# Transformer block with differential attention, spatial gating and routed experts

A Trainium2 kernel in Tile, and a series of changes to it. Each change is traced through the code, then its result is given.

For 512 tokens of width 1024 the kernel runs eight heads of differential attention and a spatial gating path, joins them in two gated `branches`, projects and normalises the result, and sends it through 32 experts taken in pairs. Many products use float32r operands that `split` has cut into a high and a low half, and `mm3` adds three matmuls for each product. Weights pass through two `raw` slots and a rotation of `W` slots, and PSUM is shared by the tags "acc" and "w" with four banks each. Trailing work is placed with `later` into `steps`, and each `step()` between groups of matmuls issues one list of it. Tracked tile dependencies supply the semaphores, and `tc.manual_schedule()` blocks keep the order in which the code is written.

## The inputs

The reference program's inputs, by name, type and shape:

~~~text
x: float32 [1, 512, 1024]
w_in: float32 [1, 1024, 6144]
b_in: float32 [1, 6144]
sg_ln_g: float32 [1, 512]
sg_ln_b: float32 [1, 512]
sg_w: float32 [1, 8, 128, 128]
sg_b: float32 [1, 8, 128]
w_branch_a: float32 [1, 512, 1024]
lam_q1: float32 [1, 64]
lam_k1: float32 [1, 64]
lam_q2: float32 [1, 64]
lam_k2: float32 [1, 64]
subln_g: float32 [1, 128]
w_branch_b: float32 [1, 1024, 1024]
w_out: float32 [1, 1024, 1024]
ln1_g: float32 [1, 1024]
ln1_b: float32 [1, 1024]
w_group: float32 [1, 1024, 4]
b_group: float32 [1, 4]
w_expert: float32 [1, 1024, 32]
b_expert: float32 [1, 32]
w_gate: float32 [1, 32, 1024, 512]
w_up: float32 [1, 32, 1024, 512]
w_down: float32 [1, 32, 512, 1024]
ln2_g: float32 [1, 1024]
ln2_b: float32 [1, 1024]
~~~

## The kernel

This version passes the check below. Parts that the changes do not touch are left out, as marked.

~~~python
import math
from contextlib import ExitStack
import concourse.bass as bass
import concourse.tile as tile
from concourse import mybir
from concourse.bass import ds
from concourse._compat import with_exitstack
F32 = mybir.dt.float32
F32R = mybir.dt.float32r
BF = mybir.dt.bfloat16
F16 = mybir.dt.float16
I32 = mybir.dt.int32
U32 = mybir.dt.uint32
AF = mybir.ActivationFunctionType
OP = mybir.AluOpType
AX = mybir.AxisListType.X
PS = bass.MemoryType.PSUM
T = 512
D = 1024
NT = 4
HEADS = 8
E = 32
FF = 512
CAP = 64
ALPHA = 2.0 ** 0.25
LAM_INIT = 0.8 - 0.6 * math.exp(-0.3 * 0)
EPS = 1e-5
BIG = 1e30
OVERFLOW_AFTER = 12
HSCALE, WSCALE = 2.0 ** 10, 2.0 ** 14
SCRATCH = 1024
OFF_Q, OFF_K, OFF_VAL, OFF_GA, OFF_GB = 1024, 2048, 3072, 4096, 5120
def dram(ap, offset, dims):
    return bass.AP(tensor=ap.tensor, offset=ap.offset + offset, ap=dims)
@with_exitstack
def hybrid_block(ctx: ExitStack, tc: tile.TileContext, x, w_in, b_in, sg_ln_g, sg_ln_b, sg_w, sg_b,
# ... lines 37 to 41 left out
    V, S, G, P = nc.vector, nc.scalar, nc.gpsimd, nc.tensor
    psum = ctx.enter_context(tc.tile_pool(name="psum", bufs=1, space=PS))
    def bank(tag):
        return psum.tile([128, 512], F32, name="ps_" + tag, tag=tag, bufs=4)
    def dump(name, t):
        if name in dbg:
            nc.sync.dma_start(dbg[name], t)
    const = ctx.enter_context(tc.tile_pool(name="const", bufs=1, side="left"))
    ident = const.tile([128, 128], F32, name="ident")
# ... lines 51 to 53 left out
    eps_c = const.tile([128, 1], F32, name="eps_c")
    G.memset(eps_c, EPS)
    def bcast(pool, src, off, n, name, **kw):
        t = pool.tile([128, n], F32, name=name, **kw)
        G.dma_start(t, dram(src, off, [[0, 128], [1, n]]))
        return t
    RS = const.tile([128, NT, E], F32, name="RS")
    O1 = const.tile([128, NT, E], F32, name="O1")
    Wm = const.tile([128, NT, E], F32, name="Wm")
    def mkpool(stack, name, side):
        return stack.enter_context(tc.tile_pool(name=name, bufs=1, side=side, reuse_waits="tile"))
    big = mkpool(ctx, "big", "right")
    def slot(tag, dtype=F32, shape=(128, 4, 512)):
# ... lines 67 to 75 left out
        return pool.tile(list(shape), dtype, name="s" + tag, tag=tag)
    g1 = ExitStack()
    gp1 = mkpool(g1, "gp1", "left")
    def split(src, hi, lo):
        S.copy(hi, src)
        V.tensor_sub(lo, src, hi.bitcast(F32))
    wcount = [0]
    def wunit(parts, nsplit=3):
        return wsplit(wload(parts), nsplit)
    def wload(parts):
        raw = big.tile([128, 2, 512], F32, name="wraw", tag="raw", bufs=2)
        c = 0
        for src, row0, ld, col0, n in parts:
            nc.sync.dma_start(raw[:, :, c:c + n], dram(src, row0 * ld + col0, [[ld, 128], [128 * ld, 2], [1, n]]))
            c += n
        return raw
    def wsplit(raw, nsplit=3):
        w = slot(f"W{wcount[0] % nsplit}", F32R, [128, 2] + list(raw.shape[1:]))
        wcount[0] += 1
        split(raw, w[:, 0], w[:, 1])
        return w[:, 0], w[:, 1]
    def mm3(o, lh, ll, rh, rl, first, last):
        P.matmul(o, lhsT=lh, rhs=rh, start=first, stop=False)
        P.matmul(o, lhsT=lh, rhs=rl, start=False, stop=False)
        P.matmul(o, lhsT=ll, rhs=rh, start=False, stop=last)
    for i in range(2):
        big.tile([128, 2, 512], F32, name="wraw", tag="raw", bufs=2)
    W_ = [slot(f"W{i}", F32R) for i in range(3)]
    X = [slot(f"X{i}", F32R) for i in range(4)]
    O = [slot(f"O{i}") for i in range(4)]
    xT = [(X[d // 2][:, 2 * (d % 2)], X[d // 2][:, 2 * (d % 2) + 1]) for d in range(8)]
    oT = []
    def load_x(d):
        t = O[d // 4][:, d % 4].rearrange("p (t c) -> p t c", t=NT)
        nc.sync.dma_start(t, dram(x, d * 128, [[D, 128], [128 * D, NT], [1, 128]]))
        return t
    def transpose_x(d, xs):
        pt = bank("w")
        for t in range(NT):
            P.transpose(pt[:, t * 128:(t + 1) * 128], xs[:, t], ident)
        split(pt, *xT[d])
    uu = gp1.tile([128, NT, 512], F32, name="uu")
    vv = gp1.tile([128, NT, 512], F32, name="vv")
    strip = gp1.tile([128, 2, 32], F32, name="strip")
# ... lines 120 to 126 left out
    dist = qp.tile([128, 512], F32, name="dist")
# ... lines 128 to 130 left out
    aT = [(ap.tile([128, n], F32R, name=f"aTh{g}"), ap.tile([128, n], F32R, name=f"aTl{g}"))
# ... lines 132 to 134 left out
    brow = gp1.tile([49, 128], F32, name="brow")
    G.dma_start(brow[0:48, :], dram(b_in, 0, [[128, 48], [1, 128]]))
    G.dma_start(brow[48:49, :], subln_g)
    bcol = const.tile([128, 49], F32, name="bcol")
    sub8 = const.tile([128, 1], F32, name="sub8")
    def bias_columns():
        pb = bank("w")
        P.transpose(pb[:, :49], brow, ident[:49, :49])
        V.tensor_copy(bcol, pb[:, :49])
        V.tensor_scalar(sub8, bcol[:, 48:49], 1.0 - LAM_INIT, None, op0=OP.mult)
    lam = const.tile([128, 1], F32, name="lam")
    lbuf = ap.tile([128, 512], F32, name="lbuf", tag="e30")
# ... lines 147 to 149 left out
    def lambda_value():
        lscr, lsum, lexp = lbuf[:, 256:320], lbuf[:, 320:322], lbuf[:, 322:324]
        for i in range(2):
            V.scalar_tensor_tensor(lscr, lq[:, 2 * i], 1.0, lq[:, 2 * i + 1], op0=OP.mult, op1=OP.mult,
                                   accum_out=lsum[:, i:i + 1])
        S.activation(lexp, lsum, AF.Exp)
        V.tensor_scalar(lam, lexp[:, 0:1], lexp[:, 1:2], LAM_INIT, op0=OP.subtract, op1=OP.add)
# ... lines 157 to 164 left out
    def unit_load(i):
# ... lines 166 to 168 left out
        if isinstance(parts, int):
            u, k4 = divmod(parts, 8)
            uraw[i] = big.tile([128, 4, 256], F32, name="wraw", tag="raw", bufs=2)
# ... lines 172 to 175 left out
    steps = []
    def later(n, *fs):
        while len(steps) < n:
            steps.append([])
        steps[n - 1] += fs
    def step():
        if steps:
            for f in steps.pop(0):
                f()
    def unit_hi(i):
        w = slot(f"W{wcount[0] % 3}", F32R, [128, 2] + list(uraw[i].shape[1:]))
        wcount[0] += 1
        S.copy(w[:, 0], uraw[i])
        usplit[i] = w[:, 0], w[:, 1]
    def unit_lo(i):
        V.tensor_sub(usplit[i][1], uraw[i], usplit[i][0].bitcast(F32))
    def unit(i):
        if i + 1 < len(unit_list):
            unit_hi(i + 1)
            later(1, lambda: unit_lo(i + 1), lambda: unit_load(i + 3))
        return usplit[i]
    def project_qk(u):
        acc = [bank("acc") for _ in range(4)]
        xs = {}
        for k2 in range(4):
            i = 6 * u + k2
            if u == 0:
# ... lines 203 to 217 left out
                if k2 == 2:
                    bias_columns()
            hi, lo = unit(i)
            for c in range(4):
                for kk in range(2):
                    k = 2 * k2 + kk
                    cs = slice(c * 128, (c + 1) * 128)
                    mm3(acc[c], hi[:, kk, cs], lo[:, kk, cs], xT[k][0], xT[k][1], k == 0, k == 7)
                if k2 == 3:
                    take_qk(u, c, acc[c])
                step()
    qk = {}
    def take_qk(u, c, ps):
        h = 2 * u + c % 2
        if c < 2:
            qk[h] = [qp.tile([128, 2, T], F32R, name="QS", bufs=3), qp.tile([128, 2, T], F32R, name="K1", bufs=3),
                     qp.tile([128, T], F32R, name="kl", bufs=3)]
        QS, K1, kl = qk[h]
        hi = qp.tile([128, T], F32R, name="qh" if c < 2 else "kh", bufs=2)
        lo = qp.tile([128, T], F32R, name="ql", bufs=2) if c < 2 else kl
        b = bcol[:, 8 * (1 + c // 2) + h:8 * (1 + c // 2) + h + 1]
        S.activation(hi, ps, AF.Identity, bias=b)
        V.scalar_tensor_tensor(lo, ps, b, hi.bitcast(F32), op0=OP.add, op1=OP.subtract)
        if c < 2:
            moves = ((QS[0:64, 0], hi[0:64]), (QS[64:128, 0], lo[0:64]),
                     (QS[64:128, 1], hi[64:128]), (QS[0:64, 1], lo[64:128]))
        else:
            moves = ((K1[0:64, 0], hi[0:64]), (K1[64:128, 0], hi[0:64]),
                     (K1[0:64, 1], hi[64:128]), (K1[64:128, 1], hi[64:128]))
        for dst, src in moves:
            nc.sync.dma_start(dst.bitcast(F32), src.bitcast(F32))
    def project_v(u):
        vh = qp.tile([128, NT, 256], F32R, name="vh", bufs=2)
        vl = qp.tile([128, NT, 256], F32R, name="vl", bufs=2)
        bv = bcast(qp, b_in, OFF_VAL + u * 256, 256, "bval")
        raw = [bank("acc") for _ in range(2)]
        for k4 in range(2):
            hi, lo = unit(6 * u + 4 + k4)
            for t in range(NT):
                ts = slice(t * 128, (t + 1) * 128)
                o = raw[t // 2][:, (t % 2) * 256:(t % 2) * 256 + 256]
                for kk in range(4):
                    k = 4 * k4 + kk
                    st = k == 0 and t % 2 == 0
                    P.matmul(o, lhsT=xT[k][0][:, ts], rhs=hi[:, kk], start=st, stop=False, skip_group_check=True)
                    P.matmul(o, lhsT=xT[k][0][:, ts], rhs=lo[:, kk], start=False, stop=False, skip_group_check=True)
                    P.matmul(o, lhsT=xT[k][1][:, ts], rhs=hi[:, kk], start=False, stop=k == 7, skip_group_check=True)
                if k4 == 1 and t % 2:
                    t2 = t // 2
                    vf = qp.tile([128, 2, 256], F32, name="vf", bufs=1)
                    V.tensor_tensor(vf, raw[t2].rearrange("p (t c) -> p t c", t=2),
                                    bv[:, None, :].to_broadcast([128, 2, 256]), op=OP.add)
                    later(1, lambda vf=vf, d=slice(2 * t2, 2 * t2 + 2): split(vf, vh[:, d], vl[:, d]))
                step()
        return vh, vl
    biases = {}
    def head_bias(h):
        if h < HEADS:
            biases[h] = ap.tile([128, 512], F32, name="bias", tag="bias")
            G.tensor_scalar(biases[h], dist, -8.0 * 2.0 ** -(h + 1), None, op0=OP.mult)
    o32 = []
    def head_steps(base, h, QS, K1, kl, vh, vl, at_once=False):
        ee, small = {}, {}
        def begin():
            small.update({n: ap.tile([128, 8], F32, name=n, bufs=2) for n in ("nmx", "sm", "ra")})
        def scores(qt):
# ... lines 284 to 291 left out
            ee[qt] = [ap.tile([128, nk], F32, name=f"e{qt}{c}", tag=f"e{qt}{c}") for c in range(2)]
# ... lines 293 to 296 left out
        def exps(qt):
            for c in range(2):
                j = qt * 2 + c
                S.activation(ee[qt][c], ee[qt][c], AF.Exp, bias=small["nmx"][:, j:j + 1], scale=-1.0,
                             accum_out=small["sm"][:, j:j + 1])
        def weights(qt):
            j, ra = slice(qt * 2, qt * 2 + 2), small["ra"]
            V.reciprocal(ra[:, j], small["sm"][:, j])
            V.tensor_scalar(ra[:, qt * 2 + 1:qt * 2 + 2], ra[:, qt * 2 + 1:qt * 2 + 2], lam, -1.0, op0=OP.mult, op1=OP.mult)
        def scale(qt):
            ra = small["ra"]
            S.activation(ee[qt][1], ee[qt][1], AF.Copy, scale=ra[:, qt * 2 + 1:qt * 2 + 2])
        def differ(qt):
            ra = small["ra"]
            V.scalar_tensor_tensor(ee[qt][0], ee[qt][0], ra[:, qt * 2:qt * 2 + 1], ee[qt][1], op0=OP.mult, op1=OP.add)
# ... lines 312 to 320 left out
        def take(g):
            z = 128 if g == 2 else 0
            split(small[g], aT[g][0][:, z:], aT[g][1][:, z:])
        def values():
            small["po"] = po = bank("w")
            vs = slice((h % 2) * 128, (h % 2) * 128 + 128)
            plan = ((0, 0, 0, 512), (1, 1, 0, 384), (2, 2, 256, 256), (3, 2, 0, 256))
            for kt, g, c0, n in plan:
                for i, (l, r) in enumerate(((vh, 0), (vh, 1), (vl, 0))):
                    P.matmul(po[:, 512 - n:], lhsT=l[:, kt, vs], rhs=aT[g][r][:, c0:c0 + n],
                             start=kt == 0 and i == 0, stop=kt == 3 and i == 2)
        def finish_head():
            o32.append(O[2 + h // 4][:, h % 4])
            S.copy(o32[h], small["po"])
        f = lambda g, *a: lambda: g(*a)
        if at_once:
            begin()
# ... lines 338 to 352 left out
        for i, g in plan:
            later(base + i + 1, g)
    def mean_squares(o32):
        pm = bank("w")
        for r in range(2):
            sq = [ap.tile([128, T], F32, name="sq", tag=tag) for tag in ("e30", "e31", "bias", "sq")]
# ... lines 359 to 364 left out
    def sublayer_norm(o32, pm):
        hw = gp.tile([128, 2, HEADS, 128], F32, name="hw")
        hsel = gp.tile([128, HEADS, 128], F32R, name="hsel")
        rms = gp.tile([128, T], F32R, name="rms")
        rinv = gp.tile([128, 2, T], F32, name="rinv")
        low = gp.tile([128, 2], F32, name="low")
# ... lines 371 to 380 left out
        V.reciprocal(rinv[:, 0], rinv[:, 0])
        S.copy(rms, rinv[:, 0])
        S.activation(rinv[:, 1], rms.bitcast(F32), AF.Copy, scale=low[:, 0:1])
        V.scalar_tensor_tensor(rms, rinv[:, 0], low[:, 1:2], rinv[:, 1], op0=OP.mult, op1=OP.add)
        on = []
        for h in range(HEADS):
            pb = bank("w")
            P.matmul(pb, lhsT=hsel[:, h], rhs=rms, start=True, stop=True)
            on.append(gp.tile([128, T], F32, name="on", bufs=2))
            V.scalar_tensor_tensor(on[h], o32[h], sub8, pb, op0=OP.mult, op1=OP.mult)
            if h % 2:
                O[h // 2] = slot(f"O{h // 2}", F32R)
                for i in range(2):
                    oT.append((O[h // 2][:, 2 * i], O[h // 2][:, 2 * i + 1]))
                    split(on[h - 1 + i], *oT[-1])
    with tc.manual_schedule():
        head_bias(0)
# ... lines 398 to 407 left out
    def project_uv(part, dst, manual):
# ... lines 409 to 412 left out
        for k2 in range(4):
            hi, lo = unit(24 + 4 * (1 - part) + k2)
            for t in range(NT):
                ts = slice(t * 128, (t + 1) * 128)
                for kk in range(2):
                    k = 2 * k2 + kk
                    mm3(acc[t], xT[k][0][:, ts], xT[k][1][:, ts], hi[:, kk], lo[:, kk], k == 0, k == 7)
                step()
        for t in range(NT):
            V.tensor_tensor(dst[:, t], acc[t], buv, op=OP.add)
            S.activation(dst[:, t], dst[:, t], AF.Gelu)
    ms = []
    with tc.manual_schedule():
        project_uv(1, vv, True)
        while steps:
            step()
    head_steps(0, 7, *qk.pop(7), vh, vl, True)
    project_uv(0, uu, False)
# ... lines 431 to 434 left out
    Z = [slot(f"Z{i}", F32R) for i in range(2)]
# ... lines 436 to 446 left out
    bsr = gp.tile([8, 128], F32, name="bsr")
# ... lines 448 to 450 left out
    bs = gp.tile([128, 8], F32, name="bs")
    V.tensor_copy(bs, pb[:, :8])
    wsr = gp.tile([128, 8, 128], F32, name="wsr")
# ... lines 454 to 456 left out
    for g in range(2):
# ... lines 458 to 460 left out
        th = gp.tile([128, 4, 128], F32R, name=f"wsh{g}")
        tl = gp.tile([128, 4, 128], F32R, name=f"wsl{g}")
        split(pt.rearrange("p (a b) -> p a b", a=4), th, tl)
        wsT.append((th, tl))
    vvh = gp.tile([128, NT, 512], F32R, name="vvh")
    vvl = gp.tile([128, NT, 512], F32R, name="vvl")
    def norm_stats(pool, src, nchunk, name):
        st = pool.tile([128, nchunk, 6], F32, name=name + "st", bufs=2)
        for i in range(nchunk):
            V.bn_stats(st[:, i], src[:, i * 512:(i + 1) * 512])
        return norm_finish(pool, st, name)
    def norm_finish(pool, st, name):
        mv = pool.tile([128, 2], F32, name=name + "mv", bufs=2)
        V.bn_aggr(mv, st)
        rstd = pool.tile([128, 1], F32, name=name + "rstd", bufs=2)
        S.activation(rstd, mv[:, 1:2], AF.Sqrt, bias=eps_c)
        V.reciprocal(rstd, rstd)
        return mv[:, 0:1], rstd
    for t in range(NT):
        mean, rstd = norm_stats(gp, vv[:, t], 1, "sg")
        V.scalar_tensor_tensor(vv[:, t], vv[:, t], mean, sgg, op0=OP.subtract, op1=OP.mult)
        V.scalar_tensor_tensor(vv[:, t], vv[:, t], rstd, sgb, op0=OP.mult, op1=OP.add)
        split(vv[:, t], vvh[:, t], vvl[:, t])
    for g in range(8):
        pm = bank("w")
# ... lines 486 to 489 left out
    for f in range(4):
        pt = bank("w")
        for t in range(NT):
            P.transpose(pt[:, t * 128:(t + 1) * 128], vv[:, t, f * 128:(f + 1) * 128], ident)
        split(pt, *zT[f])
    if "zT" in dbg:
        for f in range(4):
# ... lines 497 to 502 left out
    h = [hp.tile([128, D], F32, name=f"h{t}") for t in range(NT)]
    sTp = mkpool(ctx, "sTp", "left")
    S_ = [slot(f"S{i}", F32R) for i in range(4)]
    sT = [(S_[f // 2][:, 2 * (f % 2)], S_[f // 2][:, 2 * (f % 2) + 1]) for f in range(8)]
    slot("E1")
    slot("E2")
# ... lines 509 to 514 left out
    def big4(i, name, shape=(128, 2, T)):
        return (rp1 if i else rp0).tile(list(shape), F32, name=name, tag=f"t{i}")
    big4(0, "part")
    LA = rq.tile([128, NT, 40], F32, name="LA")
    M8 = rq.tile([128, NT, 2, 8], F32, name="M8")
    wb = rq.tile([128, NT, E], F32, name="wb")
    gx = rq.tile([128, NT, 8], F32, name="gx")
    gw = rq.tile([128, 3, NT], F32, name="gw")
# ... lines 523 to 525 left out
    NP = E // 2
    order = [(p, c) for p in range(NP - 2) for c in range(12)]
    for cs in ((0, 8), (8, 10), (10, 12)):
        order += [(p, c) for p in (NP - 2, NP - 1) for c in range(*cs)]
    where = {pc: i for i, pc in enumerate(order)}
    def chunk_load(dst, i, kk):
        p, c = order[i]
# ... lines 533 to 546 left out
    def halves(tag):
        if tag not in held:
            if tag == "raw":
                held[tag] = [big.tile([128, 2, 512], F32, name="craw", tag="raw", bufs=2) for _ in range(2)]
            else:
                c = slot(tag, F32, (128, 2, 2, 512))
                held[tag] = [c[:, kk] for kk in range(2)]
        return held[tag]
    def load_chunks(i0, i1):
        for i in range(i0, min(i1, 12 * (E // 2))):
            if i not in chunks:
                chunks[i] = halves(ring[i % len(ring)])
                for kk in range(2):
                    chunk_load(chunks[i][kk], i, kk)
    def chunk(p, r, j, k):
        return chunks[where[p, r + k // 2]][k % 2][:, j]
# ... lines 563 to 572 left out
    def front_load(i):
        if i < len(front):
            raws[i] = wload([front[i]])
            c = i - w_out0 + 8
            if 3 <= c < 13:
                load_chunks(c, c + 1)
    def front_split(i):
        if i < len(front):
            v = i - w_out0
            if v >= 5:
                ring.append(f"W{wcount[0] % 3}")
            if v == 7:
                ring.insert(-2, "raw")
            units[i] = wsplit(raws.pop(i))
    def front_unit(i):
        front_split(i + 2)
        front_load(i + 4)
        return units[i]
    desc = const.tile([128, 32], F32, name="desc")
    G.iota(desc, pattern=[[-1, 32]], base=32, channel_multiplier=0, allow_small_or_imprecise_dtypes=True)
    eid = const.tile([128, E], F32, name="eid")
    G.iota(eid, pattern=[[1, E]], base=0, channel_multiplier=0, allow_small_or_imprecise_dtypes=True)
    grp = const.tile([128, E], F32, name="grp")
    G.iota(grp.rearrange("p (g e) -> p g e", g=4), pattern=[[1, 4], [0, 8]], base=0, channel_multiplier=0,
           allow_small_or_imprecise_dtypes=True)
    io1 = const.tile([128, CAP], F32, name="io1")
    G.iota(io1, pattern=[[1, CAP]], base=1, channel_multiplier=0, allow_small_or_imprecise_dtypes=True)
    ones_b = const.tile([128, 128], BF, name="ones_b")
    G.memset(ones_b, 1.0)
    tri = const.tile([128, 128], BF, name="tri")
    G.affine_select(out=tri, in_=ones_b, pattern=[[1, 128]], compare_op=OP.is_gt, fill=0.0, base=0,
                    channel_multiplier=-1)
    sel = const.tile([128, NT, E], BF, name="sel")
    identb = const.tile([128, 128], F16, name="identb")
    V.tensor_copy(identb, ident)
    aux = const.tile([128, NT, E // 2, 8], F16, name="aux")
    for t in range(NT):
        G.memset(aux[:, t, :, 1], float(128 * t))
    G.iota(aux[:, :, :, 0], pattern=[[0, NT], [0, E // 2]], base=1, channel_multiplier=1,
           allow_small_or_imprecise_dtypes=True)
    wr = rz.tile([128, 8, 100], F32, name="wr")
    G.memset(wr, 0.0)
    nc.sync.dma_start(wr[:, :, 32:36], dram(w_group, 0, [[4, 128], [512, 8], [1, 4]]))
    nc.sync.dma_start(wr[:, :, 0:32], dram(w_expert, 0, [[32, 128], [128 * 32, 8], [1, 32]]))
    tmp = big4(2, "tmp")[:, 0]
    gbr, ones_f, br = tmp[0:16, 0:128], tmp[:, 128:256], tmp[:, 256:292]
    G.dma_start(gbr[0:8], dram(ln1_g, 0, [[128, 8], [1, 128]]))
    G.dma_start(gbr[8:16], dram(ln1_b, 0, [[128, 8], [1, 128]]))
    G.dma_start(br[:, 32:36], dram(b_group, 0, [[0, 128], [1, 4]]))
    G.dma_start(br[:, 0:32], dram(b_expert, 0, [[0, 128], [1, 32]]))
    G.memset(ones_f, 1.0)
    rs_, rc_ = rq.tile([128, 36], F32, name="rs"), rq.tile([128, 36], F32, name="rc")
    gbc = const.tile([128, 3, 8], F32, name="gbc")
    def fold_router():
        pgb = bank("w")
        P.transpose(pgb[:, :16], gbr, ident[:16, :16])
        V.tensor_copy(gbc[:, 0], pgb[:, 0:8])
        V.tensor_scalar(gbc[:, 1], gbc[:, 0], 1.0 / HSCALE, None, op0=OP.mult)
        V.tensor_copy(gbc[:, 2], pgb[:, 8:16])
        V.tensor_tensor(wr[:, :, 64:100], wr[:, :, 0:36], gbc[:, 2, :, None].to_broadcast([128, 8, 36]), op=OP.mult)
        V.tensor_tensor(wr[:, :, 0:36], wr[:, :, 0:36], gbc[:, 0, :, None].to_broadcast([128, 8, 36]), op=OP.mult)
    def router_sums():
        psc = bank("w")
        for d in range(8):
            P.matmul(psc[:, :100], lhsT=ones_f, rhs=wr[:, d], start=d == 0, stop=d == 7)
        V.tensor_copy(rs_, psc[:, 0:36])
        V.tensor_add(rc_, psc[:, 64:100], br)
    def fm_product(us, rhs, tag, done=None, between={}):
        acc = [bank(tag) for _ in range(4)]
        for k2, u in enumerate(us):
            hi, lo = u if isinstance(u, tuple) else front_unit(u)
            for c in range(4):
                cs = slice(c * 128, (c + 1) * 128)
                for kk in range(2):
                    k = 2 * k2 + kk
                    mm3(acc[c], hi[:, kk, cs], lo[:, kk, cs], rhs[k][0], rhs[k][1], k == 0, k == len(rhs) - 1)
                if k2 == len(us) - 1 and done:
                    done(c, acc[c])
                if (k2, c) in between:
                    between[k2, c]()
                step()
        return acc
    def branches(n, between):
        part = [big4(c, f"part{c}") for c in range(2)]
        pc = [part[c // 2][:, c % 2] for c in range(4)]
        at = 11 * n
        def gate_b(c, ps):
            S.activation(pc[c], ps, AF.Sigmoid, bias=bcol[:, 40 + 4 * n + c:41 + 4 * n + c])
        def branch_b(c, ps):
            V.tensor_mul(pc[c], pc[c], ps)
        fm_product(range(at, at + 4) if n else gate_units + [units[0]], xT, "acc", gate_b)
        at += 4 if n else 1
        yield
        fm_product(range(at, at + 4), oT, "w", branch_b)
        prod = fm_product(range(at + 4, at + 6), zT, "acc", None, between)
        sgt = big4(2, "sg")
        def gate_a(c, ps):
            sg = sgt[:, c % 2]
            S.activation(sg, ps, AF.Sigmoid, bias=bcol[:, 32 + 4 * n + c:33 + 4 * n + c])
            V.tensor_mul(sg, sg, prod[c])
            hi, lo = sT[4 * n + c]
            G.tensor_add(pc[c], pc[c], sg)
            later(2, lambda: S.copy(hi, pc[c]))
            later(3, lambda: V.tensor_sub(lo, pc[c], hi.bitcast(F32)))
        fm_product(range(at + 6, at + 10), xT, "w", gate_a)
    front_load(0)
    front_split(0)
    front_load(1)
    front_load(2)
    first = branches(0, {(0, 1): fold_router, (1, 1): router_sums})
    next(first)
    front_split(1)
    front_load(3)
    front_split(2)
    front_load(4)
    with tc.manual_schedule():
        for _ in first:
            pass
        load_chunks(0, 3)
        for t in range(NT):
            nc.sync.dma_start(h[t], x[0, t * 128:(t + 1) * 128, :])
        for _ in branches(1, {}):
            pass
    st1 = [rq.tile([128, 2, 6], F32, name=f"st1{t}") for t in range(NT)]
    warm = const.tile([128, 1], F32, name="warm")
    lgb0 = mv.tile([128, 2, 512], F32, name="lgb0", tag="xh")
    lg = [lgb0[:, 0], mv.tile([128, 512], F32, name="lg1", tag="ohT")]
    lb = [lgb0[:, 1], mv.tile([128, 512], F32, name="lb1", tag="tok1")]
    for n in range(2):
        for v, src in ((lg[n], ln1_g), (lb[n], ln1_b)):
            G.dma_start(v, dram(src, n * 512, [[0, 128], [1, 512]]))
            G.tensor_scalar(v, v, ALPHA, None, op0=OP.mult)
    hT0, hTs = {}, {}
    def out_proj(acc, v, t):
        hi, lo = units[w_out0 + v]
        ts = slice(t * 128, (t + 1) * 128)
        for kk in range(2):
            k = 2 * (v % 4) + kk
            mm3(acc[t], sT[k][0][:, ts], sT[k][1][:, ts], hi[:, kk], lo[:, kk], k == 0, k == 7)
    def residual(acc, n, t):
        hn = h[t][:, n * 512:(n + 1) * 512]
        V.scalar_tensor_tensor(hn, hn, ALPHA, acc[t], op0=OP.mult, op1=OP.add)
    def stats(n, t):
        V.bn_stats(st1[t][:, n], h[t][:, n * 512:(n + 1) * 512])
    def transposes(n, t):
        pt = bank("acc")
# ... lines 719 to 722 left out
        hT = hTs[n, t // 2][:, t % 2]
        S.copy(hT, pt.rearrange("p (a b) -> p a b", a=4))
        return hT
    def norm_scalars(pool, st, name):
        mv = pool.tile([128, 2], F32, name=name + "mv", bufs=2)
        V.bn_aggr(mv, st)
        rstd = pool.tile([128, 1], F32, name=name + "rstd", bufs=2)
        S.activation(rstd, mv[:, 1:2], AF.Sqrt, bias=eps_c)
        V.reciprocal(rstd, rstd)
        nb = pool.tile([128, 1], F32, name=name + "nb", bufs=2)
        V.tensor_scalar(nb, mv[:, 0:1], rstd, -1.0, op0=OP.mult, op1=OP.mult)
        return rstd, nb
    def logits_mm(t, hT1):
        pl = bank("acc")
        for d in range(8):
            src = hT0[t] if d < 4 else hT1
            P.matmul(pl[:, :36], lhsT=src[:, d % 4], rhs=wr[:, d, 0:36], start=d == 0, stop=d == 7)
        return pl
    def choose(t, pl, rstd, u):
# ... lines 742 to 745 left out
        i8 = rq.tile([128, 2, 8], U32, name="i8", bufs=2)
        M = rq.tile([128, E], F32, name="M", bufs=2)
# ... lines 748 to 755 left out
    def rank_mm(t):
        pr = bank("acc")
        for s in range(t):
            P.matmul(pr[:, :E], lhsT=ones_b, rhs=sel[:, s], start=s == 0, stop=False)
        P.matmul(pr[:, :E], lhsT=tri, rhs=sel[:, t], start=t == 0, stop=True)
        return pr
    def rank(t, pr):
        V.scalar_tensor_tensor(RS[:, t], pr[:, :E], 1.0, sel[:, t], op0=OP.add, op1=OP.mult)
        V.tensor_tensor(oh0[:, t].rearrange("p (e s) -> p e s", e=2), io1[:, None, :].to_broadcast([128, 2, CAP]),
                        RS[:, t, 0:2, None].to_broadcast([128, 2, CAP]), op=OP.is_equal)
    def evacuate(pg, first=False):
        shape = (128, 8, 128)
        xe = big4(0, "xe", shape) if first else mv.tile(list(shape), F32, name="xe", tag="xh")
# ... lines 769 to 775 left out
        return xe
    def gather0_mm(pg, t):
        for d in range(8):
            P.matmul(pg[d // 4][:, (d % 4) * 128:(d % 4 + 1) * 128], lhsT=h[t][:, d * 128:(d + 1) * 128],
                     rhs=oh0[:, t], start=d % 4 == 0 and t == 0, stop=t == NT - 1,
                     skip_group_check=True)
    def gate_exps():
        V.tensor_tensor(gx[:, :, 0:4], LA[:, :, 32:36], M8[:, :, 0, 0:1].to_broadcast([128, NT, 4]), op=OP.subtract)
        V.tensor_sub(gx[:, :, 4:5], M8[:, :, 1, 1:2], M8[:, :, 1, 0:1])
        S.activation(gx[:, :, 0:5], gx[:, :, 0:5], AF.Exp)
        S.activation(warm, eps_c, AF.Silu)
    def gate_weights():
        gs, w1, w2 = [gw[:, i] for i in range(3)]
        V.tensor_reduce(gs, gx[:, :, 0:4], axis=AX, op=OP.add)
        ex = gx[:, :, 4]
        V.scalar_tensor_tensor(w1, ex, 1.0, gs, op0=OP.add, op1=OP.mult)
        V.reciprocal(w1, w1)
        V.tensor_mul(w2, w1, ex)
        V.tensor_sub(wb, sel, O1)
        V.tensor_mul(wb, wb, w2[:, :, None].to_broadcast([128, NT, E]))
        V.tensor_mul(O1, O1, w1[:, :, None].to_broadcast([128, NT, E]))
        V.tensor_add(Wm, O1, wb)
        flat = lambda v: v.rearrange("p t e -> p (t e)")
        ax = aux.rearrange("p t q j -> p (t q) j")[:, :, 2:8].rearrange("p q (e j) -> p q e j", j=3)
        wv, rv = [flat(v).rearrange("p (q e) -> p q e", e=2) for v in (Wm, wb)]
        V.tensor_scalar(ax[:, :, :, 0], wv, WSCALE, None, op0=OP.mult)
        V.scalar_tensor_tensor(rv, wv, WSCALE, ax[:, :, :, 0], op0=OP.mult, op1=OP.subtract)
        V.tensor_copy(ax[:, :, :, 1], rv)
        V.tensor_sub(ax[:, :, :, 2], rv, ax[:, :, :, 1])
    def norm1(t):
        rstd, nb = norm_scalars(rq, st1[t], "l1")
        u = rq.tile([128, 36], F32, name="u", bufs=2)
        V.scalar_tensor_tensor(u, rs_, nb, rc_, op0=OP.mult, op1=OP.add)
        S.activation(h[t], h[t], AF.Identity, bias=nb, scale=rstd)
        return rstd, u
    with tc.manual_schedule():
        S.activation(warm, eps_c, AF.Sqrt)
        acc0 = [bank("acc") for _ in range(NT)]
        for v in range(4):
            front_unit(w_out0 + v)
            for t in range(NT):
                out_proj(acc0, v, t)
                step()
        acc1 = [bank("w") for _ in range(NT)]
        front_split(w_out0 + 6)
        for t in range(NT):
            out_proj(acc1, 4, t)
            residual(acc0, 0, t)
            stats(0, t)
        front_split(w_out0 + 7)
        for t in range(NT):
            out_proj(acc1, 5, t)
            hT0[t] = transposes(0, t)
        load_chunks(13, 17)
        ready, hT1, pl = {}, {}, {}
        def half1(t):
            hT1[t] = transposes(1, t)
            ready[t] = norm1(t)
        def rank_of(t):
            rank(t, rank_mm(t))
        for t in range(NT):
            out_proj(acc1, 6, t)
            if t >= 1:
                half1(t - 1)
            out_proj(acc1, 7, t)
            if t >= 1:
                pl[t - 1] = logits_mm(t - 1, hT1[t - 1])
            residual(acc1, 1, t)
            stats(1, t)
            if t >= 1:
                if t == 2:
                    oh0 = rq.tile([128, NT, CAP * 2], F32, name="oh0")
                if t >= 2:
                    rank_of(t - 2)
                choose(t - 1, pl[t - 1], *ready[t - 1])
        load_chunks(17, 19)
        t = NT - 1
        pg = [bank("w"), bank("w")]
        half1(t)
        gather0_mm(pg, 0)
        pl[t] = logits_mm(t, hT1[t])
        rank_of(t - 1)
        choose(t, pl[t], *ready[t])
        gather0_mm(pg, 1)
        gather0_mm(pg, 2)
# ... lines 861 to 882 left out
    AHEAD = len(ring)
# ... lines 884 to 888 left out
    HS = [sTp.tile([128, 4, D], F16, name=f"hs{i}", tag=f"S{2 + i}") for i in range(2)]
    hs = {}
    y = h
    for tag in ("ohi", "olo"):
        mw.tile([128, 512], F32, name=tag, tag=tag)
    for i in range(2):
        mw.tile([128, NT, 2, CAP], F16, name="oh", tag="oh", bufs=2)
    def split_h(t):
        hs[t] = [HS[t // 2][:, 2 * (t % 2) + j] for j in range(2)]
        S.activation(hs[t][0], h[t], AF.Copy, scale=HSCALE)
        V.scalar_tensor_tensor(hs[t][1], h[t], HSCALE, hs[t][0], op0=OP.mult, op1=OP.subtract)
    def scale_h(eng, t, n):
        cs = slice(n * 512, (n + 1) * 512)
        eng.tensor_mul(y[t][:, cs], h[t][:, cs], lg[n])
        eng.tensor_add(y[t][:, cs], y[t][:, cs], lb[n])
    def one_hot(p):
        oh = mw.tile([128, NT, 2, CAP], F16, name="oh", tag="oh", bufs=2)
        V.tensor_tensor(oh, io1[:, None, None, :].to_broadcast([128, NT, 2, CAP]),
                        RS[:, :, 2 * p:2 * p + 2, None].to_broadcast([128, NT, 2, CAP]), op=OP.is_equal)
        return oh.rearrange("p t e s -> p t (e s)")
    def gather_mm(pg, ohf, d0, d1):
        for d in range(d0, d1):
            for t in range(NT):
                for j in range(2):
                    P.matmul(pg[d // 4][:, (d % 4) * 128:(d % 4 + 1) * 128], lhsT=hs[t][j][:, d * 128:(d + 1) * 128],
                             rhs=ohf[:, t], start=d % 4 == 0 and t == 0 and j == 0, stop=t == NT - 1 and j == 1,
                             skip_group_check=True)
    def slot_info(p, ohf, tag="w"):
# ... lines 917 to 919 left out
        tid = mw.tile([128, 1], F32, name="tid", bufs=2)
        ws = mw.tile([128, 1], F32, name="ws", bufs=2)
# ... lines 922 to 925 left out
    def token_hot(tid):
        ohT = mv.tile([128, T], F32R, name="ohT", tag="ohT")
        V.tensor_scalar(ohT, tok1, tid, None, op0=OP.is_equal)
        return ohT
    def glu(pg, pu, scale=1.0 / WSCALE):
        sl = mw.tile([128, FF], F32, name="sl", tag="olo")
        S.activation(sl, pg, AF.Silu)
        V.scalar_tensor_tensor(sl, sl, scale, pu, op0=OP.mult, op1=OP.mult)
        return sl
    def glu_transpose(sl, tag="w", hT=None):
        pt = bank(tag)
        for f in range(4):
            P.transpose(pt[:, f * 128:(f + 1) * 128], sl[:, f * 128:(f + 1) * 128], ident)
        if hT is None:
            hT = mv.tile([128, 4, 128], F32, name="hT", tag="xh")
        S.copy(hT, pt.rearrange("p (a b) -> p a b", a=4))
        return hT
    def down_mm(p, n, hT, ks=range(4), po=None):
# ... lines 944 to 951 left out
    def down(p, n, hT, ws):
        po = down_mm(p, n, hT)
        oh = mw.tile([128, 512], F32R, name="ohi", tag="ohi")
        ol = mw.tile([128, 512], F32R, name="olo", tag="olo")
        S.activation(oh, po, AF.Copy, scale=ws)
        V.scalar_tensor_tensor(ol, po, ws, oh.bitcast(F32), op0=OP.mult, op1=OP.subtract)
        return oh, ol
    def combine(p, n, ohT, oh, ol):
        pcs = [bank("w") for _ in range(NT)]
        for i, o in enumerate((oh, ol)):
            for t in range(NT):
                P.matmul(pcs[t], lhsT=ohT[:, t * 128:(t + 1) * 128], rhs=o, start=i == 0, stop=i == 1)
        for t in range(NT):
            yn = y[t][:, n * 512:(n + 1) * 512]
            V.tensor_add(yn, yn, pcs[t])
    def overflow():
        mx = nc.values_load(cnti[0:1, E:E + 1], min_val=0, max_val=T)
        with tc.If(mx > CAP):
            wov = O1
            V.scalar_tensor_tensor(wov, RS, float(CAP), Wm, op0=OP.is_gt, op1=OP.mult)
            ecur = mw.tile([128, 1], F32, name="ecur")
            V.memset(ecur, float(E + 1))
            with tc.For_i(0, E, 1) as e:
                V.tensor_scalar(ecur, ecur, -1.0, None, op0=OP.add)
                ce = nc.values_load(cnti[0:1, ds(e, 1)], min_val=0, max_val=T)
                with tc.If(ce > CAP):
                    for t in range(NT):
                        wc = mw.tile([128, 1], F32, name="wc")
                        scr = mw.tile([128, E], F32, name="oscr")
                        V.scalar_tensor_tensor(scr, desc, ecur, wov[:, t], op0=OP.is_equal, op1=OP.mult, accum_out=wc)
                        pgu = [bank("acc"), bank("acc")]
                        for d2 in range(2):
                            hx = mw.tile([128, 4, 128], F32, name="hx", tag="ohi")
# ... lines 985 to 994 left out
                            for i in range(4):
                                k = 4 * d2 + i
                                for src, o in ((w_gate, pgu[0]), (w_up, pgu[1])):
                                    for c in range(2):
                                        cs = slice(c * 256, (c + 1) * 256)
                                        w = mw.tile([128, 1, 256], F32, name="ow")
# ... lines 1001 to 1004 left out
                        aT = glu_transpose(glu(*pgu, 1.0), hT=mv.tile([128, 4, 128], F32, name="aT", tag="ohT"))
                        for n in range(2):
                            po = bank("acc")
                            for k in range(4):
                                for c in range(2):
                                    cs = slice(n * 512 + c * 256, n * 512 + (c + 1) * 256)
                                    w = mw.tile([128, 1, 256], F32, name="ow")
# ... lines 1012 to 1017 left out
    st2 = [mw.tile([128, 2, 6], F32, name=f"st2{t}") for t in range(NT)]
    cnti = const.tile([1, E + 1], I32, name="cnti")
    def counts():
        pn = bank("w")
        for t in range(NT):
            P.matmul(pn[:32, :E], lhsT=ones_b[:, :32], rhs=sel[:, t], start=t == 0, stop=t == NT - 1)
        V.tensor_copy(cnti[:, :E], pn[0:1, :E])
        V.tensor_reduce(cnti[:, E:E + 1], pn[0:1, :E], axis=AX, op=OP.max)
    warm2 = mw.tile([128, 1], F32, name="warm2")
    def ln2_params():
        l2 = halves(ring[12 * (E // 2) % len(ring)])
        for i, src in enumerate((ln2_g, ln2_b)):
            nc.sync.dma_start(l2[i], dram(src, 0, [[0, 128], [512, 2], [1, 512]]))
        return l2
    def y_banks():
        pc = [bank("w") for _ in range(NT)]
        return pc, lambda t: P.matmul(pc[t], lhsT=ident, rhs=y[t][:, 512:], start=True, stop=False,
                                      skip_group_check=True)
    def pair(p, gu, ohf, nxt):
# ... lines 1037 to 1057 left out
    def last_pairs(gu, ohf, nxt):
# ... lines 1059 to 1079 left out
        def split_out(p, n, po, cs):
            oh, ol = [v[:, cs] for v in ov[p, n]]
            S.activation(oh, po[:, cs], AF.Copy, scale=ws[p])
            V.scalar_tensor_tensor(ol, po[:, cs], ws[p], oh.bitcast(F32), op0=OP.mult, op1=OP.subtract)
        pg = [bank("acc"), bank("acc")]
        expand(pp[0], gu, ohf, "w", lambda: gather_mm(pg, nxt, 0, 8))
        xe = evacuate(pg)
        pc, preload = y_banks()
        gu = gate_up(pp[1], xe, preload)
        S.activation(warm2, eps_c, AF.Silu)
# ... lines 1090 to 1105 left out
        def combine1(p, cs, stop=False):
            for h in range(2):
                for t in range(NT):
                    P.matmul(pc[t][:, cs], lhsT=ohT[p][:, t * 128:(t + 1) * 128], rhs=ov[p, 1][h][:, cs],
                             start=False, stop=stop and h == 1, skip_group_check=True)
        def columns(po, m):
# ... lines 1112 to 1139 left out
        combine1(pp[1], rest, True)
        finish(l2, pc)
    def finish(l2, pc):
        mv2 = mw.tile([128, NT, 2], F32, name="mv2")
        sc = mw.tile([128, NT, 2], F32, name="sc")
# ... lines 1145 to 1147 left out
        def shift(t):
            P.matmul(pz[t], lhsT=ident, rhs=l2[1][:, 1], start=True, stop=False, skip_group_check=True)
        def aggregate(t):
            V.bn_aggr(mv2[:, t], st2[t])
            S.activation(sc[:, t, 0:1], mv2[:, t, 1:2], AF.Sqrt, bias=eps_c)
        def scaled(t):
            V.scalar_tensor_tensor(z[:, t], pc[t], mv2[:, t, 0:1], l2[0][:, 1], op0=OP.subtract, op1=OP.mult)
        def offset(t):
            V.tensor_scalar(sc[:, t, 1:2], mv2[:, t, 0:1], sc[:, t, 0:1], -1.0, op0=OP.mult, op1=OP.mult)
        def normal(t):
            yn = y[t][:, 0:512]
            S.activation(yn, yn, AF.Identity, bias=sc[:, t, 1:2], scale=sc[:, t, 0:1])
        def affine(eng, t, cs=slice(0, 512)):
            yn = y[t][:, cs]
            eng.tensor_mul(yn, yn, l2[0][:, 0, cs])
            eng.tensor_add(yn, yn, l2[1][:, 0, cs])
        def first(t):
            yn = y[t][:, 0:512]
            nc.sync.dma_start(out[0, t * 128:(t + 1) * 128, 0:512], yn)
        def second(t):
            P.matmul(pz[t], lhsT=diag[:, t], rhs=z[:, t], start=False, stop=True, skip_group_check=True)
            S.copy(y[t][:, 512:], pz[t])
            nc.sync.dma_start(out[0, t * 128:(t + 1) * 128, 512:], y[t][:, 512:])
        shift(0)
        for t in range(NT):
            V.bn_stats(st2[t][:, 1], pc[t])
            if t > 1:
                offset(t - 1)
# ... lines 1176 to 1203 left out
    with tc.manual_schedule():
# ... lines 1205 to 1213 left out
        tok1 = mv.tile([128, T], F32, name="tok1", tag="tok1")
# ... lines 1215 to 1226 left out
_INS = ['x', 'w_in', 'b_in', 'sg_ln_g', 'sg_ln_b', 'sg_w', 'sg_b', 'w_branch_a', 'lam_q1', 'lam_k1', 'lam_q2',
        'lam_k2', 'subln_g', 'w_branch_b', 'w_out', 'ln1_g', 'ln1_b', 'w_group', 'b_group', 'w_expert', 'b_expert',
        'w_gate', 'w_up', 'w_down', 'ln2_g', 'ln2_b']
_OUTS = [((1, 512, 1024), 'float32')]
def kernel(**inputs):
# ... lines 1232 to 1236 left out
    for name in _INS:
        a = _np.ascontiguousarray(inputs[name])
        arrays[f"in_{name}_dram"] = a
        args.append(nc.dram_tensor(f"in_{name}_dram", a.shape, mybir.dt.from_np(a.dtype), kind="ExternalInput").ap())
    for i, (shape, dtype) in enumerate(_OUTS):
        dt = mybir.dt.from_np(_np.dtype(dtype))
        args.append(nc.dram_tensor(f"out_{i}_dram", shape, dt, kind="ExternalOutput").ap())
# ... lines 1244 to 1249 left out
~~~

## The check

Each version is built for the chip and then run in the instruction-level simulator with its race detector on. The run must end, and the outputs must be finite and agree with the reference within bounds. A version can fail by a data race (a PSUM bank conflict among them), a semaphore race, a deadlock, NaN or inf, wrong values, a read of memory that it has not written, or a refusal by the build. The simulator fills memory that was never written with NaN and refuses most reads of bytes that still belong to an earlier tile. Tile gives a tile its slot at its first write; tiles of one tag take their slots in the order in which the code first writes them, while other ready work may be reordered; a deadlock over slots is found when the kernel is built.

## Change 1, to the kernel above

~~~diff
--- before.py
+++ after.py
@@ -650,7 +650,6 @@
                     done(c, acc[c])
                 if (k2, c) in between:
                     between[k2, c]()
-                step()
         return acc
     def branches(n, between):
         part = [big4(c, f"part{c}") for c in range(2)]
~~~

The change removes the `step()` call from the inner loop of `fm_product`, while `gate_a` still queues its copy and subtraction into `sT` with `later`. Two things are to be checked: whether the queued reads of `pc` from the first `branches` call are issued before the second call's `part` tiles take those slots, and whether each `sT` pair is written before `out_proj` reads it.

In `gate_a`, `later(2, ...)` puts each copy in `steps[1]` and `later(3, ...)` each subtraction in `steps[2]`. With no `step()` in `fm_product`, the first call's four copies and four subtractions stay queued through all of `branches(1, {})`. The next `step()` follows `out_proj(acc0, v, t)`.

`part[0]` holds `pc[0]` and `pc[1]` under tag `t0`; `big4` passes no `bufs`, and every printed pool has `bufs=1`. The second call's `gate_b` needs that slot for `S.activation(pc[c], ps, AF.Sigmoid`. The first `part0` keeps it until its two copies and two subtractions have read it. Those copies are held behind the activation: they come on Scalar, whose queue the Trainium skill's PSUM page calls strict FIFO, after the `S.copy` of `front_split(w_out0 + 2)` in the next `tc.manual_schedule()` block, and the `raw` load of that split needs slots that splits behind the activation must free. The activation waits for the slot, the slot for the copies, and the copies for the activation.

A second fault is that `out_proj(acc0, 0, 0)` reads `sT[0]` before any pop. The slot deadlock is met first, because it is found while the kernel is built.

Verdict: it deadlocks.

Result: the version deadlocked.

~~~text
DeadlockException: Deadlock detected!
Tile part0_3226 (needed by I-3330, InstActivation from kernel.py::659) is waiting for a slot of tag 't0' of pool 'rp0' (bufs=1); all of that tag's slots are held by part0_2758.
Tile wraw_3359 (needed by I-3360, InstDMACopy from kernel.py::89) is waiting for a slot of tag 'raw' of pool 'big' (bufs=2); all of that tag's slots are held by wraw_3293, wraw_3322.
If the tiles on a line above must be live at the same time, raise bufs= for their tag or give some of them another tag.
  line 1243, in kernel: with tile.TileContext(nc) as tc:
~~~

## Change 2, to the kernel above

~~~diff
--- before.py
+++ after.py
@@ -624,7 +624,7 @@
     rs_, rc_ = rq.tile([128, 36], F32, name="rs"), rq.tile([128, 36], F32, name="rc")
     gbc = const.tile([128, 3, 8], F32, name="gbc")
     def fold_router():
-        pgb = bank("w")
+        pgb = bank("acc")
         P.transpose(pgb[:, :16], gbr, ident[:16, :16])
         V.tensor_copy(gbc[:, 0], pgb[:, 0:8])
         V.tensor_scalar(gbc[:, 1], gbc[:, 0], 1.0 / HSCALE, None, op0=OP.mult)
~~~

In `fold_router`, the PSUM tile `pgb` is now taken from the tag "acc" instead of the tag "w". Two things are to be checked: whether the four "acc" slots suffice for `pgb` and the four `prod` accumulators that stay live until `gate_a`, and whether the Vector reads that release `pgb` can finish without waiting on a matmul queued behind the accumulator that needs its slot.

`fold_router` runs at `(0, 1)` of the product over `zT`, so the first writes under "acc" come in the order `acc[0]`, `acc[1]`, `pgb`, `acc[2]`, `acc[3]`. `bank` gives the tag `bufs=4`, and the earlier "acc" tiles were read out by `gate_b`. The first four tiles fill the slots. Of the five only `acc[3]` must wait for another of them, and the slot it gets is that of `pgb`, since the other three live until `gate_a`.

`pgb` is read by `V.tensor_copy(gbc[:, 0], pgb[:, 0:8])` and `V.tensor_copy(gbc[:, 2], pgb[:, 8:16])`, both issued before the first matmul into `acc[3]`. Ahead of them on Vector stand the multiplications of `branch_b` and the weight subtraction of `front_split(7)`. Its `W` slot was last used by unit 4, the last of `branch_b`, whose matmuls precede the transpose. Every matmul those Vector instructions need is therefore ahead of `acc[3]` on Tensor.

Each bank tile fills its own 2 KiB bank, so the matmul with `start` into `acc[3]` clears no other accumulator's bits, by the zero-region rule of the Trainium skill's PSUM page.

Verdict: it passes the check.

Result: the version passed the check.

## Change 3, to the kernel above

~~~diff
--- before.py
+++ after.py
@@ -815,7 +815,6 @@
             front_unit(w_out0 + v)
             for t in range(NT):
                 out_proj(acc0, v, t)
-                step()
         acc1 = [bank("w") for _ in range(NT)]
         front_split(w_out0 + 6)
         for t in range(NT):
~~~

The change removes the `step()` call from the loop that runs `out_proj` into `acc0`, leaving `gate_a` to queue its copies and subtractions with `later` as before. Two things are to be checked: whether the `step()` calls in `fm_product` drain everything the last `gate_a` calls put in `steps`, and whether both halves of `sT[6]` and `sT[7]` are written before `out_proj` reads them.

In the last product of `branches(1, {})`, each `gate_a` call for c = 0 to 3 is followed by one `step()`. `later(2, ...)` and `later(3, ...)` count from the head of the queue. The four pops take an empty list; the copy for `sT[4]`; the subtraction for `sT[4]` with the copy for `sT[5]`; and the subtraction for `sT[5]` with the copy for `sT[6]`. Two lists remain: the subtraction for `sT[6]` with the copy for `sT[7]`, then the subtraction for `sT[7]`.

The deleted line popped these two lists after t = 0 and t = 1 of v = 0. Now `out_proj(acc0, 3, 0)` arrives with both still queued. For k = 6 the third matmul of `mm3` takes `lhsT=ll`, which is `sT[6][1]`, plane 1 of `S_[3]`. Nothing has written that plane, nor planes 2 and 3, which form `sT[7]`.

If those bytes still belong to an earlier tile, the read is refused there. On a chip the matmul would add stale data into `acc0`.

Verdict: it reads memory that it has not written, or goes out of bounds.

Result: the version read memory that it had not written, or went out of bounds.

~~~text
RuntimeError: Attempt to read data for sbuf tensor sS3_2690 (id: 327) accessed memory that's potentially conflicting with
  - sgg_2527 (line 57, id: 297)
~~~
